# A change to a kernel

A Trainium2 kernel in raw Bass. Each change is traced through the code before it is run; then its result is given, and at the end why.

## The inputs

From the reference program:

~~~python
D_MODEL = 1024
BATCH = 1
SEQ = 256
DEPTH = 2
MIX_WIDTH = D_MODEL
GDN_HEADS = 4
GDN_HEAD_DIM = 128
GDN_WIDTH = GDN_HEADS * GDN_HEAD_DIM
GDN_CONV = 4
GDN_CHUNK = 64
NSA_HEADS = 8
NSA_KV_HEADS = 2
NSA_HEAD_DIM = 64
NSA_WIDTH = NSA_HEADS * NSA_HEAD_DIM
NSA_KV_WIDTH = NSA_KV_HEADS * NSA_HEAD_DIM
CMP_LEN = 32
CMP_STRIDE = 16
CMP_HIDDEN = 2 * NSA_HEAD_DIM
SEL_BLOCK = 64
N_SELECT = 16
WINDOW = 512
Q_BLOCK = 128
ROPE_THETA = 500000.0
ROT_DIM = NSA_HEAD_DIM // 4
D_FF = 2816
N_ADA = 9
NORM_EPS = 1e-6
IN_SIZES = (3 * GDN_WIDTH, GDN_WIDTH, GDN_HEADS, GDN_HEADS,
            NSA_WIDTH, NSA_KV_WIDTH, NSA_KV_WIDTH, NSA_KV_WIDTH,
            NSA_KV_WIDTH, NSA_KV_WIDTH, NSA_KV_WIDTH, 3 * NSA_HEADS)
IN_WIDTH = sum(IN_SIZES)
N_MIXERS = 2
N_META = 16
BLOCK = 128
EPS = 1e-6
NEG_INF = -1e30
FOX_HEADS = 16
FOX_HEAD_DIM = D_MODEL // FOX_HEADS
FOX_IN = 3 * D_MODEL + FOX_HEADS
FOX_FORGET_BIAS = 2.0
HG_HEADS = 8
HG_KEY_DIM = 128
N_GROUPS = 4
TOP_K = 2
def setup_inputs(seed=0):
    out = dict(first_inputs(seed))
    for name, value in second_inputs(seed + 1).items():
        if name != "x":
            out[name + "_2"] = value
    return out
def setup_inputs(seed=0):
    import zlib
    import numpy as np
    out = dict(_drawn_inputs(seed))
    spreads = {}
    factors = {'norm_g': 2.789,
     'gdn_norm_g': 5.031,
     'cmp_pe_k': 4.696,
     'nsa_norm_g': 4.081,
     'fox_norm_2': 3.613,
     'fox_b_f_2': 2.75,
     'fox_q_norm_2': 4.021,
     'fox_k_norm_2': 7.068,
     'hg_norm_2': 3.996,
     'hg_b_f_2': 64.0,
     'hg_lb_logits_2': 2.976,
     'hg_o_norm_2': 14.468,
     'moe_b_grp_2': 23.765,
     'moe_b_rt_2': 16.221,
     'moe_norm_2': 6.003}
    for name, (base, spread) in spreads.items():
        noise = np.random.default_rng([zlib.crc32(name.encode()), seed]).standard_normal(out[name].shape)
        drawn = base * np.exp(spread * noise) if base else spread * noise
        out[name] = jnp.asarray(drawn.astype(out[name].dtype))
    for name, factor in factors.items():
        out[name] = (out[name] * factor).astype(out[name].dtype)
    return out
~~~

## The kernel

This version passes the check below. Parts that the changes do not touch are left out, as marked.

~~~python
import itertools
from contextlib import ExitStack
import numpy as np
import concourse.bass as bass
from concourse import mybir
P = 128
D = 1024
KC = D // P
T1 = 256
META = 16
T2 = T1 + META
DEPTH = 2
# ... lines 13 to 17 left out
W = 64
SLOTS = 2 * T2
# ... lines 20 to 25 left out
RING = 8
# ... lines 27 to 29 left out
KT2 = ((0, META), (META, P), (META + P, P))
# ... lines 31 to 33 left out
HI_RING = 6
# ... lines 35 to 45 left out
CONST, NCONST = layout([("ident", P), ("ones", P), ("invf", 1), ("eps", 1), ("upper", P), ("negrow", T2), ("strict", P),
# ... lines 47 to 55 left out
def stage_list():
    out = [("ada", 0, 0, ADA_FIRST)]
    for l in range(DEPTH):
        out += [("ffn", l, 0), ("mix", l), ("ffn", l, 1)]
    return out + [("final",), ("fox",), ("moe", 0), ("hg",), ("moe", 1)]
# ... lines 61 to 77 left out
    return range(first, first + MIX_ADA[l][p]) if p < 6 else ()
def share_slab(l, i, step):
    return 2 + 3 * step + share_past(l, i, step) + (3 if step + 1 < FFN_STEPS else 1)
FFN_STEPS = F // STEP
# ... lines 82 to 87 stand in the diff
        if st[0] == "ada":
            out += [("ada", st[1], s) for s in range(st[2], st[3])]
        elif st[0] == "ffn":
            out += [("gate", st[1], st[2], 0, "pe"), ("up", st[1], st[2], 0, "pe")]
            for s in range(FFN_STEPS):
# ... lines 93 to 96 left out
                out += [("ada", layer, i) for i in range(lo, hi)]
        elif st[0] == "mix":
            for p, i in enumerate(MIX_ORDER):
                out += [("cmpw", st[1], s, "pe") for s in range(2)] if p == 8 else []
                out += [("mixin", st[1], i, "pe")] + [("ada", st[1], n) for n in mix_share(st[1], p)]
# ... lines 102 to 107 left out
        elif st[0] == "moe":
# ... lines 109 to 118 left out
HG_CUT = META + P
# ... lines 120 to 127 left out
def fox_work(n):
    return [(w[0], int(w[1:])) for w in FOX_FILL.get(n, ())]
# ... lines 130 to 139 left out
def releases(plan):
    count = dict(up_done=0, y_done=0, ada_sum=0, proj_done=0, xu=0, xd=0)
    out = []
    for s in plan:
# ... lines 144 to 153 left out
        elif s[0] == "edown":
            name, n = "xd", 1
# ... lines 156 to 162 left out
        elif s[0] == "ada":
# ... lines 164 to 169 left out
def slab_jobs(s):
    return {"mixin": (2, 2, 3, 3, 2, 2, 6, 6, 2, 2, 2, 3, 3, 2), "cmpw": (1, 4), "mixout": (18, 2, 2, 2), "foxout": (10, 2, 2, 2), "hgout": (10, 2, 2, 2),
            "foxin": (2,) * 8 + (3,) * 4,
            "hgin": (2,) * 8 + (3,) * 4 + (2,) * 4}.get(s[0], (2,) * 4)[s[-2]]
def stage_jobs(st):
# ... lines 175 to 196 left out
    elif st[0] == "hg":
        out += [("hq", c, c // 2, c % 2 * P, "act") for c in range(2 * KC)]
        value = lambda t: [("hv", (i, t), 8 + i, 0, "act") for i in range(4)]
        gate = lambda c0: [("hgate", c, 12 + c // 2, c % 2 * P, "act") for c in range(c0, c0 + 4)]
        out += value(0) + value(1) + gate(0) + value(2) + gate(4)
# ... lines 202 to 205 left out
def job_table(stages):
    jobs, read, n = [], [], {"act": 0, "dve": 0}
    for st in stages:
        for j in stage_jobs(st):
            n[j[4]] += 1
            jobs.append(j)
            read.append(("proj_" + j[4], n[j[4]]))
    return jobs, read
def norm_bank(stages, q):
    return 0 if stages[q - 1][0] in ("ada", "ffn") else 7
def x_written(stages):
    out, steps, jobs, dve_jobs, h = [("x_in", 16)], 0, 0, 0, 0
    for st in stages:
        h += KC if st[0] != "ada" else 0
        if st[0] == "ffn":
            steps += FFN_STEPS
            out.append(("y_added", KC * (steps // FFN_STEPS)))
        elif st[0] == "moe":
            out.append(("moe_x", MOE_ADDS * (st[1] + 1)))
        elif st[0] in ("mix", "fox", "hg"):
# ... lines 226 to 236 left out
def slab_array(s, a):
    k = s[0]
    part = lambda w, i, at=0: rows(w[:, at + i * COLS:at + (i + 1) * COLS], KC)
    if k == "ada":
# ... lines 241 to 271 left out
def vec_pack(a):
    two = lambda v: np.concatenate([v, v]).reshape(P, 1)
    conv = a["gdn_conv_w"].reshape(DEPTH * 4 * 12, P)
    parts = {
        "c": cols(a["c"][0], KC), "ada_b": cols(a["ada_b"], DEPTH * NADA), "norm_g": cols(a["norm_g"], DEPTH * 3 * KC),
        "final_g": cols(a["final_norm_g"], KC), "conv": conv.T, "gdn_g": a["gdn_norm_g"].T,
        "nsa_g": np.concatenate([two(a["nsa_norm_g"][l]) for l in range(DEPTH)], axis=1),
        "fox_g": cols(a["fox_norm_2"], KC), "qg": two(a["fox_q_norm_2"][0]), "kg": two(a["fox_k_norm_2"][0]),
# ... lines 280 to 291 left out
def const_pack():
    r = np.arange(P)
    q, k = r[:, None], r[None, :]
    out = {"ident": np.eye(P), "ones": np.ones((P, P)), "upper": q <= k, "strict": k < q, "blk64": q // 64 == k // 64}
# ... lines 296 to 333 left out
class Marks:
# ... lines 335 to 341 left out
    def value(self, engine, key):
        return self.noted[engine][key] if self.noted else 1
def build(nc, ap, stages, marks):
    plan = slab_plan(stages)
    free, arrive = releases(plan), arrivals(plan)
    with ExitStack() as ctx:
        sb = lambda name, shape, dt=F32: ctx.enter_context(nc.sbuf_tensor(name, shape, dt))
# ... lines 349 to 356 left out
        sq = sb("sq", [P, KC, T2])
        hid = sb("hid", [P, 2, 2, T2])
# ... lines 359 to 364 left out
        ps = ctx.enter_context(nc.psum_tensor("ps", [P, 8, 512], F32))
        col = lambda name, i=0, n=1: vec[:, VEC[name][0] + i:VEC[name][0] + i + n]
        cst = lambda name, i=0, n=P: const[:, CONST[name][0] + i:CONST[name][0] + i + n]
        ident, ones, upper = cst("ident"), cst("ones"), cst("upper")
# ... lines 369 to 378 left out
        aside = [v.rearrange("p (k n) -> p k n", k=2) for v in
                 (sq.rearrange("p k n -> p (k n)")[:, 0:SLAB], view(21264, SLAB))]
        s = {n: sem(n) for n in (
            "consts", "tables_in", "x_in", "meta_in", "pos_in", "cond_ready", "cond_rows", "cond_wide", "table_ready", "act_chain", "dve_chain",
            "sq_ready", "ss_ready", "rstd_ready", "h_mul", "h_ready", "ada_sum", "w_hi", "w_lo",
            "h_hi", "h_lo",
            "up_done", "silu_done", "hid_done", "y_done", "y_added", "aside_in", "proj_done", "proj_act",
            "proj_dve", "rope_ready", "out_done", "pe_step", "act_step", "dve_step",
            "xu", "xd", "moe_x",
            *(f"{n}{l}" for l in range(2) for n in ("gb_in", "gb_ps", "gb_ready", "gated", "d_up", "d_silu", "d_hid",
                                                    "d_y", "dense_pe", "dense_act", "dense_dve",
                                                    "sparse_pe", "sparse_act", "sparse_dve")))}
        slot_loaded = [sem(f"slot{i}_loaded") for i in range(RING)]
        def slab_here(eng, i):
            slot, value = arrive[i]
            eng.wait_ge(slot_loaded[slot], value)
# ... lines 395 to 402 left out
        def _(sp):
            sp.dma_start(vec[:, 0:VEC_EARLY], ap["vec"][:, 0:VEC_EARLY]).then_inc(s["consts"], 16)
            sp.dma_start(const[:, 0:CONST_EARLY], ap["const"][:, 0:CONST_EARLY]).then_inc(s["consts"], 16)
            sp.dma_start(x[:, :, META:T2], ap["xT"].rearrange("p (k n) -> p k n", k=KC)).then_inc(s["x_in"], 16)
            def load_tables():
                sp.dma_start(x[:, :, 0:META], ap["metaT"].rearrange("p (k n) -> p k n", k=KC)).then_inc(s["meta_in"], 16)
                sp.dma_start(arena[:, 0:T1].bitcast(I32), ap["pos"]).then_inc(s["pos_in"], 16)
                sp.dma_start(vec[:, VEC_EARLY:], ap["vec"][:, VEC_EARLY:]).then_inc(s["tables_in"], 16)
                sp.dma_start(const[:, CONST_EARLY:], ap["const"][:, CONST_EARLY:]).then_inc(s["tables_in"], 16)
            def load(i):
                if i >= RING:
                    name, value = free[i - RING]
                    sp.wait_ge(s[name], value)
                if paired(plan, i):
                    name, value = free[i + 1 - RING]
                    sp.wait_ge(s[name], value)
                    both = ap["slabs"][i:i + 2].rearrange("n p w -> (n p w)").rearrange("(p w) -> p w", p=P)
                    sp.dma_start(ring[:, i % RING:i % RING + 2, :].rearrange("p n w -> p (n w)"), both)\
# ... lines 421 to 423 left out
                sp.dma_start(ring[:, i % RING, 0:w], ap["slabs"][i, :, 0:w]).then_inc(slot_loaded[i % RING], 16)
            edges = list(itertools.accumulate(len(slab_plan([st])) for st in stages))
            moe_at = {at - 6 * NE + 2 + RING: q for q, (at, st) in enumerate(zip(edges, stages)) if st[0] == "moe"}
            for i in range(len(plan)):
                if i in moe_at:
                    q = moe_at[i]
                    sp.wait_ge(s["ss_ready"], sum(r[0] != "ada" for r in stages[:q + 1]))
                    for hh in range(2):
                        sp.dma_start(aside[hh].rearrange("p k n -> p (k n)"), ap["aside"][2 * stages[q][1] + hh])\
                            .then_inc(s["aside_in"], 16)
                if not (i and paired(plan, i - 1)):
                    load(i)
# ... lines 436 to 444 stand in the diff
            def mark(ins, *key):
                marks.put(name(engine), key)
                ins.then_inc(s[name(engine)], 1)
            def await_(other, *key):
                eng.wait_ge(s[name(other)], marks.value(name(other), key))
            return mark, await_
        jobs, job_read = job_table(stages)
# ... lines 452 to 457 stand in the diff
        blocks = [slice(32 * b, 32 * b + 32) for b in range(4)]
        KCMP, HC, VCMP, CB = SMALL + 264, 11108, 11168, 11296
        VB, KBE, KD, DECT, LL, QE, TT, OT, NW, STATE, VN = (11300, 12324, 13348, 14372, 15396, 16420, 17444, 18468,
                                                           19492, 20004, 20516)
# ... lines 462 to 474 left out
        nsa_out = hid.rearrange("p a b n -> p (a b n)")[:, 0:2 * 4 * P].rearrange("p (i n) -> p i n", i=2)
# ... lines 476 to 478 left out
        def taken(eng, q, *key):
            name, value = job_read[job_at[q] + mix_jobs.index(key)]
            eng.wait_ge(s[name], value)
        before = lambda q, e: sum(j[4] == e for j in jobs[:job_at[q]])
# ... lines 483 to 523 left out
        XE, PM, PRQ, ROWS, HTOK, XS, SILE, HTE, HIDE, YSB, GE, GTMP = (2620, 3644, 5276, 5470, 6560, 9632, 14496, 15008,
# ... lines 525 to 529 left out
        POSQ, SLOT, SLQ, GATE = GBC, RT + 392, RT + 398, RT + 404
# ... lines 531 to 533 left out
        def up_at(e, k, hh):
            return (4 * e if e < 2 else 8 + 6 * (e - 2)) + 2 * k + hh
        def down_at(e, hh):
            return (6 + 6 * e if e + 1 < NE else 6 * NE - 4) + hh
# ... lines 538 to 547 left out
        def split_seq(q, st):
            return [i for i in split_slabs if slab_at[q] <= i < slab_at[q + 1]] if st[0] == "ffn" else []
        def norm_of(st):
            if st[0] == "ffn" or st[0] == "mix":
# ... lines 552 to 554 left out
            name, at = {"final": ("final_g", 0), "fox": ("fox_g", 0), "hg": ("hg_g", 0)}.get(st[0], ("moe_g", None))
# ... lines 556 to 559 left out
        def sum_slab(eng, i):
            _, l, at = plan[i]
            slab_here(eng, i)
            wt = ring[:, i % RING, :].rearrange("p (f k) -> p f k", f=2)
# ... lines 564 to 570 left out
        def _(pe):
            trip = [None]
            def w(name, value, per_trip):
                pe.wait_ge(s[name], value if trip[0] is None else trip[0] * per_trip + value)
# ... lines 575 to 578 left out
            def run_jobs(q, st, lo, hi, slab, job, rhs=h, h_at=None, behind=False):
                n = T1 if st[0] == "mix" else T2
                seen = None
                for i, (kind, idx, sl, c0, _) in list(enumerate(stage_jobs(st)))[lo:hi]:
# ... lines 583 to 593 left out
                    wt = slab_view(nth_slab(st, slab, sl))
                    if kind == "cmp":
                        wt = slab_view(nth_slab(st, slab, sl), 16)
# ... lines 597 to 632 left out
                    elif kind in ("vtok", "gba", "fv", "hv"):
# ... lines 634 to 636 left out
                        if kind == "gba":
                            wt = ring[:, nth_slab(st, slab, sl) % RING, 0:KC * 32].rearrange("p (k n) -> p k n", k=KC)
# ... lines 639 to 653 left out
            def pe_l2(q, l, idx, b):
                if idx % 2 == 0:
                    await_("act", q, "sq", idx // 2)
# ... lines 657 to 921 left out
            def hg_scan(q, st, slab, job):
# ... lines 923 to 1001 left out
                for p in range(2):
                    await_("act", q, "hosq", 1 + p)
                    for c in range(4):
                        mm = nc.tensor.matmul(ps[:, p, c * P:(c + 1) * P], ones, sq[:, 4 * p + c, HG_CUT:T2], start=True,
# ... lines 1006 to 1016 left out
            def keep_clock(b, n):
                for _ in range(n):
                    nc.tensor.matmul(bank(b, T2), ident, h[:, 0, 0:T2], start=True, stop=True)
            def unread(b, n):
                for _ in range(n):
                    nc.tensor.matmul(bank(b, T1), ident, const[:, 0:T1], start=True, stop=True)
            def sort_tokens(q, l):
# ... lines 1024 to 1026 left out
                for u in range(3):
                    un = KT2[u][1]
                    mm = nc.tensor.matmul(ps[:, 7, 0:NE], ones[0:un], m3[0:un, u], start=(u == 0), stop=(u == 2))
                mark(mm, q, "count")
                for u in range(3):
                    un = KT2[u][1]
                    for t in range(u, 3):
                        mm = nc.tensor.matmul(ps[:, 6, NE * t:NE * t + NE], (upper if u == t else ones)[0:un], m3[0:un, u],
# ... lines 1035 to 1043 left out
            def gather(q, half, mark_at, wait_at, banks, ks=range(KC)):
                hi, lo, pm = part(HTOK, 3, D), part(HTLO, 3, D), part(PM, 3, SLOTS)
                for four in (ks[0:4], ks[4:]):
                    for t, (at, size) in enumerate(KT2):
                        wait_at("dve", q, "pm", half, t)
                        for k in four:
                            if t == 0:
                                wait_at("dve", q, "lo", 2 + 3 * (k // 4))
                            for w, rows_of in enumerate((hi, lo)):
                                mm = nc.tensor.matmul(bank(banks[k - ks[0]], T2), rows_of[0:size, t, k * P:(k + 1) * P],
                                                      pm[0:size, t, half * T2:(half + 1) * T2], start=(t == 0 and w == 0),
                                                      stop=(t == 2 and w == 1))
                            if t == 2:
                                mark_at(mm, q, "xs", half, k)
            def slot_rows(q):
                await_("dve", q, "gates")
                for t, (at, size) in enumerate(KT2):
                    for v, c in enumerate((SLQ, SLQ + 1, GATE, GATE + 1)):
                        value = view(c + 2 * t, 1)[0:size].to_broadcast([size, P])
                        mm = nc.tensor.matmul(ps[:, 4 + v, at:at + size], value, ident[0:size, 0:size],
                                              start=True, stop=True)
                return mm
            def sparse_pe(q, l, slab):
                mark2, await2 = stepper("pe", l)
                xe, hte, hide = view(XE, 2, KC, W), view(HTE, 2, 2 * P), view(HIDE, 2, 2, P)
                xs = view(XS, KC, SLOTS + W)
                ysb, ge = view(YSB, 2, 512), view(GE, 2, T2)
                def up_part(e, k):
                    if e == 0:
                        await_("act", q, "xs", 0, 4 * k + 3)
                    elif k == 0:
                        await2("act", "xe", e)
                        if e >= 2:
                            await2("dve", "hte", e - 2)
                    for hh in range(2):
                        slab_here(pe, slab + up_at(e, k, hh))
                    for c in range(4):
                        rows_of = xe[:, e % 2, 4 * k + c] if e else xs[:, 4 * k + c, 0:W]
                        for hh in range(2):
                            wt = slab_view(slab + up_at(e, k, hh), 4)
                            mm = nc.tensor.matmul(ps[W * hh:W * hh + W, e % 2, :], rows_of, wt[:, c],
                                                  start=(k == 0 and c == 0), stop=(k == 1 and c == 3))
                    mm.then_inc(s["xu"], 1)
                def turn(e):
                    await2("dve", "hte", e)
                    if e:
                        await2("dve", "hide", e - 1)
# ... lines 1091 to 1093 left out
                def down_part(e):
                    await2("dve", "hide", e)
                    if e:
                        await2("act", "ysb", e - 1)
                    for hh in range(2):
                        if e:
                            slab_here(pe, slab + down_at(e, hh))
                            wt = slab_view(slab + down_at(e, hh), 2)
                        else:
                            pe.wait_ge(s["aside_in"], 32 * (l + 1))
                            wt = aside[hh]
                        for j in range(2):
                            for dh in range(2):
                                mm = nc.tensor.matmul(ps[W * dh:W * dh + W, 3, :], hide[:, e % 2, j, W * hh:W * hh + W],
                                                      wt[:, j, 512 * dh:512 * dh + 512], start=(hh == 0 and j == 0),
# ... lines 1109 to 1116 stand in the diff
                        n = 8 * e + 2 * i
                        if n >= 4:
                            pe.wait_ge(s["moe_x"], MOE_ADDS * l + 2 * (n - 2))
                        for dh in range(2):
                            rows64 = slice(W * dh, W * dh + W)
                            mm = nc.tensor.matmul(ps[:, 4 + 2 * (i % 2) + dh, 0:T2], ysb[rows64, e % 2, i * P:(i + 1) * P],
                                                  ge[rows64, e % 2], start=True, stop=True)
                        mark2(mm, "add", e, i)
                up_part(0, 0)
                up_part(0, 1)
                mark2(slot_rows(q), "rows")
                for e in range(NE):
# ... lines 1129 to 1148 stand in the diff
                for k in range(KC):
                    pe.wait_ge(s["h_mul"], h_at + k + 1)
                    mm = nc.tensor.matmul(ps[0:36, 4, 0:T2], wr[:, k], h[:, k, 0:T2], start=(k == 0), stop=(k == KC - 1))
                mark(mm, q, "lgt")
                token_rows(q, 0)
                await_("act", q, "lgt")
                for t, at in enumerate((0, META, META + P)):
# ... lines 1156 to 1160 left out
            def dense_pe(q, l, slab):
                steps = 2 * NE
                mark2, await2 = stepper("pe", l, "dense")
                def up(k):
                    ex, hh = divmod(k, 2)
                    for f in range(2):
# ... lines 1167 to 1169 left out
                        for j, b in ((0, 0), (1, 2)):
                            for kk in range(2):
                                i = slab + up_at(ex, kk, hh)
                                if f == 0 and j == 0:
                                    slab_in(i)
                                wt = slab_view(i, 4)
                                for c in range(4):
                                    at = j * STEP + f * P
                                    mm = nc.tensor.matmul(bank(b + f, T2), wt[:, c, at:at + P], h[:, 4 * kk + c, 0:T2],
                                                          start=(kk == 0 and c == 0), stop=(kk == 1 and c == 3))
                        if hh and f:
# ... lines 1181 to 1183 left out
                def down(k):
                    ex, hh = divmod(k, 2)
                    i = slab + down_at(ex, hh)
                    wt = slab_view(i, 2) if ex else aside[hh]
                    w(f"d_hid{l}", 2 * k + 2, 16)
                    if ex:
# ... lines 1190 to 1202 stand in the diff
                        w(f"gb_ready{l}", e, 4)
                    nc.tensor.matmul(bank(6, T2), ones[0:NE], view(GSEL, 2, T2)[0:NE, e % 2], start=True, stop=True)\
                        .then_inc(s[f"gb_ps{l}"], 1)
                def step(k):
# ... lines 1207 to 1211 left out
                for k in range(4, KC):
                    await_("act", q, "xs", 0, k)
                await2("dve", "gt")
# ... lines 1215 to 1234 left out
                with pe.Else():
                    sparse_pe(q, l, slab)
            summed = [0] * (len(stages) + 1)
            norms_before = [sum(r[0] != "ada" for r in stages[:q]) for q in range(len(stages) + 1)]
# ... lines 1239 to 1247 stand in the diff
            def ss_behind(q, c):
                if c % 2 and c >= 3 and q < len(stages):
                    ss_pair(q, (c - 3) // 2)
            def spread_cond():
# ... lines 1252 to 1260 left out
            def up_split(t, i, n, first=False, h_at=None):
                for f in range(2):
# ... lines 1263 to 1265 left out
                    for j in range(2):
# ... lines 1267 to 1269 left out
                        cols = slice(f * P, (f + 1) * P)
# ... lines 1271 to 1276 left out
            def down_split(q, t, i, n, a):
# ... lines 1278 to 1280 left out
                for d in range(KC):
                    cols = slice(d * P, (d + 1) * P)
# ... lines 1283 to 1291 left out
            for q, st in enumerate(stages):
                slab = slab_at[q]
                if st[0] == "ada":
                    spread_cond()
                    for pair in range(4):
                        ss_pair(q + 1, pair)
                    continue
                n, _, shift = norm_of(st)
                for pair in range(summed[q], 4):
                    ss_pair(q, pair)
# ... lines 1302 to 1305 left out
                if st[0] == "ffn":
# ... lines 1307 to 1381 left out
        def _(act):
            chain = [0]
            trip = [None]
            def w(name, value, per_trip):
                act.wait_ge(s[name], value if trip[0] is None else trip[0] * per_trip + value)
# ... lines 1387 to 1390 left out
            def split_hi(i):
                m = split_at[i]
                slab_here(act, i)
                if m >= HI_RING:
                    name, value = free[split_slabs[m - HI_RING]]
                    act.wait_ge(s[name], value)
# ... lines 1397 to 1417 left out
            def mix_task(q, st, i):
# ... lines 1419 to 1422 left out
                if kind in ("qkv", "z"):
                    act.wait_ge(s["proj_done"], j + 1)
                    dst = view(QI, 12, T1 + 3)[:, idx, 3:] if kind == "qkv" else view(ZS, 4, T1)[:, idx]
                    nc.scalar.copy(dst, bank(b, T1)).then_inc(s["proj_act"], 1)
# ... lines 1427 to 1606 left out
            def hg_act(q, job, st):
# ... lines 1608 to 1701 left out
                for p in range(2):
                    await_("pe", q, "hon", 1 + p)
                    v = sq[:, 4 * p:4 * p + 4, HG_CUT:T2]
# ... lines 1705 to 1708 left out
            def take_sorted(q, half, mark_at, wait_at, banks, ks=range(KC)):
                xs = view(XS, KC, SLOTS + W)
                for k in ks:
                    wait_at("pe", q, "xs", half, k)
                    if half == 1 and k == 0:
                        await_("dve", q, "xpad")
                    mark_at(nc.scalar.copy(xs[:, k, half * T2:(half + 1) * T2], bank(banks[k - ks[0]], T2)), q, "xs", half, k)
            def sparse_act(q, l):
                mark2, await2 = stepper("act", l)
# ... lines 1718 to 1724 left out
                def silu_e(e):
                    act.wait_ge(s["xu"], 2 * NE * l + 2 * e + 2)
                    if e >= 2:
                        await2("dve", "hte", e - 2)
                    mark2(nc.scalar.activation(sile[:, e % 2], ps[:, e % 2, 0:STEP], ACT.Silu), "sile", e)
                def take_y(e):
                    act.wait_ge(s["xd"], 2 * NE * l + 2 * e + 2)
                    if e >= 2:
                        await2("pe", "add", e - 2, 3)
                    mark2(nc.scalar.copy(ysb[:, e % 2], ps[:, 3, :]), "ysb", e)
                await_("act", q, "xs", 0, KC - 1)
                gather(1)
                silu_e(0)
                for e in range(NE):
                    if 2 <= e and e + 1 < NE:
                        silu_e(e + 1)
                    if e == 2:
                        take_sorted(q, 1, mark2, await2, (4, 5, 6, 7), PIECES[2])
                        await2("act", q, "xs", 1, KC - 1)
                    if e + 2 < NE:
                        gather(e + 2)
                    if e < 2:
                        silu_e(e + 1)
                        take_sorted(q, 1, mark2, await2, (4, 5, 6, 7), PIECES[e])
                    take_y(e)
            def route(q, l):
# ... lines 1751 to 1760 left out
                await_("dve", q, "pair")
                mark(nc.scalar.activation(view(PAIR, 3), view(PAIR, 3), ACT.Exp), q, "pair")
            def dense_act(q, l):
                steps = 2 * NE
                mark2, await2 = stepper("act", l, "dense")
                def gates(e):
                    w(f"gb_ps{l}", e + 1, 4)
                    nc.scalar.copy(view(GBC, 2, T2)[:, e % 2], bank(6, T2)).then_inc(s[f"gb_ready{l}"], 1)
                def step(k):
# ... lines 1770 to 1773 left out
                    for f in range(2):
# ... lines 1775 to 1781 left out
                        nc.scalar.activation(sil[:, f, 0:T2], bank(f, T2), ACT.Silu).then_inc(s[f"d_silu{l}"], 1)
                await2("pe", "gt")
# ... lines 1784 to 1801 left out
                    sparse_act(q, l)
            def norm_root(q, n_norm, n):
                if stages[q][0] == "fox":
                    act.wait_ge(s["meta_in"], 16)
# ... lines 1806 to 1814 stand in the diff
            def shifted(st, n_h, n, shift):
                for k in range(KC):
                    act.wait_ge(s["h_mul"], n_h + k + 1)
                    if st[0] == "ffn":
# ... lines 1819 to 1833 left out
            for q, st in enumerate(stages):
                slab = slab_at[q]
                if st[0] == "ada":
# ... lines 1837 to 1842 left out
                if stages[q - 1][0] != "ada":
                    norm_root(q, n_norm, n)
                first = stages[q - 1][0] == "ada"
# ... lines 1846 to 1854 left out
                if st[0] == "ffn":
# ... lines 1856 to 1870 left out
                elif st[0] == "mix":
# ... lines 1872 to 1874 left out
                    def evict(i):
# ... lines 1876 to 1881 left out
                        nc.scalar.copy(dst, bank((job + i) % 4, T1)).then_inc(s["proj_act"], 1)
# ... lines 1883 to 1944 left out
        def _(dve):
            chain = [0]
            trip = [None]
            def w(name, value, per_trip):
                dve.wait_ge(s[name], value if trip[0] is None else trip[0] * per_trip + value)
# ... lines 1950 to 1981 left out
            def y_out(q, st, job, first, n):
                for c in range(KC):
                    dve.wait_ge(s["proj_done"], job + first + c + 1)
                    n = P if st[0] in ("hg", "mix") else n
                    src, xd = bank((job + first + c) % 4, n), x[:, c, T2 - n:T2]
# ... lines 1987 to 1992 left out
            def gdn_gates(q, l):
                ba, u8, sp, na = view(SMALL, 2, 32), view(SMALL + 184, 2, 4), view(SMALL + 192, 2, 4), view(SMALL + 204, 2, 4)
# ... lines 1995 to 1999 left out
                mark(nc.vector.scalar_tensor_tensor(out=sp, in0=u8, scalar=0.0, in1=na, op0=ALU.max, op1=ALU.add), q, "sp")
                await_("dve", q, "sp")
# ... lines 2002 to 2093 left out
            def y_half(q, st, job, lo, hi):
                for c in range(lo, hi):
                    dve.wait_ge(s["proj_done"], job + 45 + c + 1)
                    xd = x[:, c, T2 - T1:T2]
                    nc.vector.scalar_tensor_tensor(out=xd, in0=bank(4 + c % 2, T1), scalar=gate_col(st[1], 1, c), in1=xd,
                                                   op0=ALU.mult, op1=ALU.add).then_inc(s["proj_dve"], 1)
            def gdn(q, l, job):
# ... lines 2101 to 2178 left out
                for t in range(2):
# ... lines 2180 to 2187 left out
                    for c in {0: range(3), 1: range(3, KC)}[t]:
                        dve.wait_ge(s["proj_done"], job + 53 + c + 1)
                        xd = x[:, c, META:META + P]
                        nc.vector.scalar_tensor_tensor(out=xd, in0=ps[:, (7, 5)[c % 2], 0:P], scalar=gate_col(l, 1, c), in1=xd,
                                                       op0=ALU.mult, op1=ALU.add).then_inc(s["proj_dve"], 1)
            def nsa_rope(q, l):
                nqk, tmp = view(NQK, 7, T1), view(RTMP, 2, T1)
                for b in range(4):
                    m = 2 if b < 3 else 1
                    two = lambda t: t.rearrange("p (a n) -> p a n", a=1).to_broadcast([P, m, T1])
# ... lines 2198 to 2289 left out
            def fox_in(q, job, d):
                i = job + fox_job(d)
                dve.wait_ge(s["proj_done"], i + 1)
                nc.vector.tensor_copy(fox_chunk(d), bank(i % 2, T2)).then_inc(s["proj_dve"], 1)
            def fox_half(q, job, c):
                i = job + 28 + c
                dve.wait_ge(s["proj_done"], i + 1)
                nc.vector.tensor_tensor(x[:, c], bank(i % 2, T2), x[:, c], ALU.add).then_inc(s["proj_dve"], 1)
# ... lines 2298 to 2334 left out
            def hg_dve(q, job):
# ... lines 2336 to 2448 left out
                for p, (cs, ts) in enumerate(((slice(0, 8), slice(0, HG_CUT)), (slice(0, 4), slice(HG_CUT, T2)),
                                              (slice(4, 8), slice(HG_CUT, T2)))):
                    await_("act", q, "hon", p)
                    mark(nc.vector.scalar_tensor_tensor(out=ho[:, cs, ts], in0=ho[:, cs, ts], scalar=col("hg_og"),
                                                        in1=sq[:, cs, ts], op0=ALU.mult, op1=ALU.mult), q, "hon", p)
# ... lines 2454 to 2458 left out
            def low_rows(q, g):
# ... lines 2460 to 2462 left out
                cut = slice(4 * half * P, 4 * (half + 1) * P)
# ... lines 2464 to 2475 left out
            def sort_tokens(q, l):
# ... lines 2477 to 2485 left out
                mark(nc.vector.tensor_tensor_scan(starts, ones[:, 0:NE], cnt, 0.0, ALU.mult, ALU.add), q, "ends")
# ... lines 2487 to 2509 left out
                pair, gate = view(PAIR, 3), view(GATE, 3, 2)
                await_("act", q, "gexp")
                mark(nc.vector.tensor_reduce(view(GSUM, 3), view(GEXP, 3, 4), X_AXIS, ALU.add), q, "gsum")
                await_("act", q, "pair")
                await_("dve", q, "gsum")
                mark(nc.vector.scalar_tensor_tensor(out=view(GDEN, 3), in0=pair, scalar=1.0, in1=view(GSUM, 3),
# ... lines 2516 to 2519 left out
                mark(nc.vector.tensor_tensor(gate[:, :, 1], gate[:, :, 0], pair, ALU.mult), q, "gates")
                place(q, 1)
                mark(nc.vector.memset(view(XS, KC, SLOTS + W)[:, :, SLOTS:], 0.0), q, "xpad")
            def sparse_dve(q, l):
                mark2, await2 = stepper("dve", l)
                sile, hte, hide = view(SILE, 2, 2 * P), view(HTE, 2, 2 * P), view(HIDE, 2, 2 * P)
                ge, tmp, rows4 = view(GE, 2, T2), view(GTMP, 2, T2), view(ROWS, 4, T2)
                def hidden_e(e):
                    await2("act", "sile", e)
                    if e >= 2:
                        await2("pe", "turn", e - 2)
                    mark2(nc.vector.tensor_tensor(hte[:, e % 2], ps[:, e % 2, STEP:2 * STEP], sile[:, e % 2], ALU.mult),
                          "hte", e)
                def take_turn(e):
                    await2("pe", "turn", e)
                    if e >= 2:
                        dve.wait_ge(s["xd"], 2 * NE * l + 2 * (e - 1))
                    mark2(nc.vector.tensor_copy(hide[:, e % 2], ps[:, 2, 0:2 * P]), "hide", e)
                def gate_rows(e):
                    if e:
                        await2("dve", "ge", e - 1)
# ... lines 2541 to 2544 left out
                    if e >= 2:
                        await2("pe", "add", e - 2, 3)
                    await2("dve", "gtmp", e, 1)
                    mark2(nc.vector.tensor_tensor(ge[:, e % 2], tmp[:, 0], tmp[:, 1], ALU.add), "ge", e)
# ... lines 2549 to 2571 stand in the diff
                rev = cst("rev", PER_GROUP - n, n).rearrange("p (a n) -> p a n", a=1).to_broadcast([P, 3, n])
                mark(nc.vector.tensor_reduce(top, values, X_AXIS, ALU.max), q, name + "max")
                await_("dve", q, name + "max")
                mark(nc.vector.tensor_tensor(cand, values, wide(top), ALU.is_equal), q, name + "eq")
# ... lines 2576 to 2581 left out
            def route(q, l):
# ... lines 2583 to 2605 left out
                mark(nc.vector.tensor_tensor(view(PAIR, 3), view(EMAX2, 3), view(EMAX1, 3), ALU.subtract), q, "pair")
# ... lines 2607 to 2615 left out
            def dense_dve(q, l):
# ... lines 2617 to 2623 left out
                def gated(k):
                    par = k % 2
                    w(f"gb_ready{l}", k // 2 + 1, 4)
                    for f in range(2):
                        u = 2 * k + f
                        w(f"d_silu{l}", u + 1, 16)
                        nc.vector.tensor_tensor(hid[:, par, f, 0:T2], bank(2 + f, T2), sil[:, f, 0:T2], ALU.mult)\
                            .then_inc(s[f"gated{l}"], 1)
                        w(f"gated{l}", 2 * k + f + 1, 16)
                        nc.vector.tensor_tensor(hid[:, par, f, 0:T2], hid[:, par, f, 0:T2],
# ... lines 2634 to 2647 stand in the diff
                            select_gates((k + 1) // 2 + 1)
                        gated(k + 1)
                    dense_add(k)
                mark2, await2 = stepper("dve", l, "dense")
# ... lines 2652 to 2655 left out
                await2("dve", "og")
# ... lines 2657 to 2680 left out
            def norm(n_norm, n_h, n, scale, shift, out, last):
                if last is not None:
                    for name, value in last:
                        dve.wait_ge(s[name], value)
# ... lines 2685 to 2689 left out
            def split_lo(i):
                dve.wait_ge(s["w_hi"], split_at[i] + 1)
                wt = slab_view(i)
                nc.vector.tensor_tensor(low_view(i), wt, hi_slab(i).bitcast(F32), ALU.subtract)\
                    .then_inc(s["w_lo"], 1)
            def hidden_split(t, n):
                for f in range(2):
                    u = 2 * t + f
                    v, v_hi = hid[:, t % 2, f, 0:n], hid_hi[:, t % 2, f]
# ... lines 2699 to 2713 left out
            def y_add(t, n, gate):
                for d in range(KC):
                    if d % 2 == 0:
                        dve.wait_ge(s["y_done"], KC * t + d + 2)
                    xd = x[:, d, T2 - n:T2]
                    ins = nc.vector.scalar_tensor_tensor(out=xd, in0=ps[:, 3 + d // 2, d % 2 * T1:d % 2 * T1 + n],
                                                         scalar=gate(d), in1=xd, op0=ALU.mult, op1=ALU.add)
# ... lines 2721 to 2745 left out
            for q, st in enumerate(stages):
                if st[0] == "ada":
# ... lines 2748 to 2876 left out
def kernel(**inputs):
    import concourse.bacc as bacc
    from concourse.bass_utils import run_bass_kernel_spmd
    stages = stage_list()
    arrays = host_arrays({k: np.asarray(v) for k, v in inputs.items()}, stages)
    noted = None
    for _ in range(2):
# ... lines 2884 to 2886 left out
        ap["outT"] = nc.dram_tensor("outT", (P, KC * T1), F32, kind="ExternalOutput").ap()
# ... lines 2888 to 2892 left out
~~~

## The check

Each version is built for the chip and then run in the instruction-level simulator with its race detector on. The run must end, and the outputs must be finite and agree with the reference within bounds. A version can fail by a data race, a semaphore race, a deadlock, NaN or inf, wrong values, a read of memory that it has not written, or a refusal by the build. The simulator fills memory that was never written with NaN and refuses most reads of bytes that still belong to an earlier tile.

## Change 1, to the kernel above

~~~diff
--- before.py
+++ after.py
@@ -82,6 +82,8 @@
 GATHER_BANKS = (6, 7, 0, 1, 2, 3, 4, 5)
 PIECES = (range(0, 3), range(3, 6), range(6, KC))
 MOE_ADDS = 2 * KC * NE
+MOE_LEFT = (6, 4, 2, 0)
+MOE_ORDER = (0, 4, 1, 5, 2, 6, 3, 7)
 def slab_plan(stages):
     out = []
     for st in stages:
@@ -436,9 +438,12 @@
                 if i == RING + 1:
                     load_tables()
             name, value = x_written(stages)[-1]
-            sp.wait_ge(s[name], value)
-            sp.dma_start(ap["outT"].rearrange("p (k n) -> p k n", k=KC), x[:, :, META:T2]).then_inc(s["out_done"], 16)
-            sp.wait_ge(s["out_done"], 16)
+            for i in range(4):
+                sp.wait_ge(s[name], value - MOE_LEFT[i])
+                two = slice(i, i + 5, 4)
+                sp.dma_start(ap["outT"].rearrange("p (k n) -> p k n", k=KC)[:, two], x[:, two, META:T2])\
+                    .then_inc(s["out_done"], 16)
+            sp.wait_ge(s["out_done"], 64)
         def stepper(engine, l=None, path="sparse"):
             eng = {"pe": nc.tensor, "act": nc.scalar, "dve": nc.vector}[engine]
             name = (lambda e: e + "_step") if l is None else (lambda e: f"{path}_{e}{l}")
@@ -452,6 +457,7 @@
         written = x_written(stages)
         bank = lambda i, n=512: ps[:, i, 0:n]
         xs = lambda n: x[:, :, T2 - n:T2]
+        square_pair = lambda q, i: slice(i, i + 5, 4) if stages[q - 1][0] == "moe" else slice(2 * i, 2 * i + 2)
         QI, QO, ZS, NQK, VC, KC2, VT, SMALL = 0, 3108, 6180, 7204, 8996, 9252, 10276, 10788
         UU, PC, LOW, DDC, UC, TC = 0, 1024, 1536, 2048, 2304, 2560
         low_at = lambda lev: view(LOW + 256 * (lev % 2), 8, 32)
@@ -1109,8 +1115,8 @@
                                                       stop=(hh == 1 and j == 1))
                         mm.then_inc(s["xd"], 1)
                 def combine(e):
-                    if e < 2:
-                        await2("act", q, "xs", 1, PIECES[e + 1][-1])
+                    if e < 3:
+                        await2("act", q, "xs", 1, PIECES[e][-1])
                     await2("act", "ysb", e)
                     await2("dve", "ge", e)
                     for i in range(4):
@@ -1129,20 +1135,18 @@
                     if e + 1 < NE:
                         up_part(e + 1, 0)
                     turn(e)
+                    if e:
+                        combine(e - 1)
                     if e + 1 < NE:
                         up_part(e + 1, 1)
                     if e < 3:
                         if e == 0:
                             await2("dve", "rows")
-                        elif e == 1:
-                            await2("act", q, "xs", 1, PIECES[0][-1])
                         else:
-                            pe.wait_ge(s["moe_x"], MOE_ADDS * l + 2 * KC)
+                            pe.wait_ge(s["moe_x"], MOE_ADDS * l + 2 * KC * e)
                         gather(q, 1, mark2, lambda engine, *key: (await2 if engine == "act" else await_)(engine, *key),
                                (4, 5, 6, 7), PIECES[e])
                     down_part(e)
-                    if e:
-                        combine(e - 1)
                 combine(NE - 1)
             def route(q, l, h_at):
                 wr = col("wr", l * KC * 36, KC * 36).rearrange("p (k n) -> p k n", k=KC)
@@ -1190,13 +1194,13 @@
                         slab_in(i)
                     else:
                         pe.wait_ge(s["aside_in"], 32 * (l + 1))
-                    for d in range(KC):
-                        if KC * k + d >= 2:
-                            w("moe_x", MOE_ADDS * l + KC * k + d - 1, 8 * KC)
+                    for i, d in enumerate(MOE_ORDER):
+                        if KC * k + i >= 2:
+                            w("moe_x", MOE_ADDS * l + KC * k + i - 1, 8 * KC)
                         for f in range(2):
-                            mm = nc.tensor.matmul(bank(4 + d % 2, T2), wt[:, f, d * P:(d + 1) * P], hid[:, hh, f, 0:T2],
+                            mm = nc.tensor.matmul(bank(4 + i % 2, T2), wt[:, f, d * P:(d + 1) * P], hid[:, hh, f, 0:T2],
                                                   start=(f == 0), stop=(f == 1))
-                        mm.then_inc(s[f"d_y{l}" if d < KC - 1 else "xd"], 1)
+                        mm.then_inc(s[f"d_y{l}" if i < KC - 1 else "xd"], 1)
                 def spread_gates(e):
                     w(f"gb_in{l}", e + 1, 4)
                     if e:
@@ -1239,9 +1243,10 @@
             def ss_pair(q, pair):
                 n, nb = norm_of(stages[q])[0], norms_before[q]
                 pe.wait_ge(s["sq_ready"], 4 * nb + pair + 1)
-                for k in (2 * pair, 2 * pair + 1):
-                    mm = nc.tensor.matmul(bank(norm_bank(stages, q), n), ones, sq[:, k, 0:n], start=(k == 0),
-                                          stop=(k == KC - 1))
+                two = sq[:, square_pair(q, pair), 0:n]
+                for k in range(2):
+                    mm = nc.tensor.matmul(bank(norm_bank(stages, q), n), ones, two[:, k], start=(pair == 0 and k == 0),
+                                          stop=(pair == 3 and k == 1))
                 if pair == 3:
                     mm.then_inc(s["ss_ready"], 1)
                 summed[q] = pair + 1
@@ -1806,9 +1811,10 @@
                 name, value = written[q]
                 nc.scalar.preload_act_table_set("natural_log_exp_and_others")
                 for i in range(4):
-                    act.wait_ge(s[name], value if name in ("moe_x", "x_in") else value - 6 + 2 * i)
-                    nc.scalar.activation(sq[:, 2 * i:2 * i + 2, 0:n], x[:, 2 * i:2 * i + 2, T2 - n:T2], ACT.Square)\
-                        .then_inc(s["sq_ready"], 1)
+                    left = {"moe_x": MOE_LEFT[i], "x_in": 0}.get(name, 6 - 2 * i)
+                    act.wait_ge(s[name], value - left)
+                    two = square_pair(q, i)
+                    nc.scalar.activation(sq[:, two, 0:n], x[:, two, T2 - n:T2], ACT.Square).then_inc(s["sq_ready"], 1)
                 act.wait_ge(s["ss_ready"], n_norm + 1)
                 link(nc.scalar.activation(rstd[:, 0:n], bank(norm_bank(stages, q), n), ACT.Ln, scale=1.0 / D, bias=eps))
                 nc.scalar.activation(rstd[:, 0:n], rstd[:, 0:n], ACT.Exp, scale=-0.5).then_inc(s["rstd_ready"], 1)
@@ -2549,23 +2555,21 @@
                 def add(e):
                     for i in range(4):
                         await2("pe", "add", e, i)
-                        for dh in range(2):
-                            d = 4 * dh + i
-                            if e:
-                                dve.wait_ge(s["moe_x"], MOE_ADDS * l + 2 * (8 * (e - 1) + 2 * i + dh + 1))
-                            nc.vector.tensor_tensor(x[:, d], ps[:, 4 + 2 * (i % 2) + dh, 0:T2], x[:, d], ALU.add)\
-                                .then_inc(s["moe_x"], 2)
+                        if e:
+                            dve.wait_ge(s["moe_x"], MOE_ADDS * l + 2 * (8 * (e - 1) + 2 * i + 2))
+                        two, b = x[:, i:i + 5:4], 4 + 2 * (i % 2)
+                        nc.vector.tensor_tensor(two, ps[:, b:b + 2, 0:T2], two, ALU.add).then_inc(s["moe_x"], 4)
                 await2("pe", "rows")
                 mark2(nc.vector.tensor_copy(view(ROWS, 4, T2), ps[:, 4:8, 0:T2]), "rows")
                 await2("dve", "rows")
                 hidden_e(0)
                 for e in range(NE):
                     take_turn(e)
+                    if e:
+                        add(e - 1)
                     gate_rows(e)
                     if e + 1 < NE:
                         hidden_e(e + 1)
-                    if e:
-                        add(e - 1)
                 add(NE - 1)
             def first_of(q, name, values, top, cand, index, onehot, n):
                 wide = lambda v: v.rearrange("p (t a) -> p t a", a=1).to_broadcast([P, 3, n])
@@ -2634,14 +2638,14 @@
                                                 view(GBC, 2, T2)[:, k // 2 % 2], ALU.mult)\
                             .then_inc(s[f"d_hid{l}"], 1)
                 def dense_add(k):
-                    for d in range(KC):
-                        if d < KC - 1:
-                            w(f"d_y{l}", (KC - 1) * k + d + 1, 8 * (KC - 1))
+                    for i, d in enumerate(MOE_ORDER):
+                        if i < KC - 1:
+                            w(f"d_y{l}", (KC - 1) * k + i + 1, 8 * (KC - 1))
                         else:
                             w("xd", 2 * NE * l + k + 1, 8)
                         if k:
-                            w("moe_x", MOE_ADDS * l + KC * (k - 1) + d + 1, 8 * KC)
-                        nc.vector.tensor_tensor(x[:, d], bank(4 + d % 2, T2), x[:, d], ALU.add).then_inc(s["moe_x"], 1)
+                            w("moe_x", MOE_ADDS * l + KC * (k - 1) + i + 1, 8 * KC)
+                        nc.vector.tensor_tensor(x[:, d], bank(4 + i % 2, T2), x[:, d], ALU.add).then_inc(s["moe_x"], 1)
                 def step(k):
                     if k + 1 < steps:
                         if (k + 1) % 2 == 0 and (k + 1) // 2 + 1 < NE:
~~~

### Trace

1. The diff, hunk by hunk.
- Adds `MOE_LEFT = (6, 4, 2, 0)` and `MOE_ORDER = (0, 4, 1, 5, 2, 6, 3, 7)`.
- SP: the output leaves in four DMAs of chunk pairs (i, i+4), with waits on `moe_x` and then `out_done` 64.
- `square_pair`: chunks (i, i+4) after a moe stage, else (2i, 2i+1).
- `combine`: the `xs` wait uses `PIECES[e]` for e < 3.
- `sparse_pe`: `combine(e - 1)` moves to just after `turn(e)`; the gather waits change (banks 4 to 7).
- `dense_pe` and `dense_add`: chunk order, banks 4 and 5, `d_y`, `xd`, `moe_x`.
- `ss_pair` and `norm_root`: pair slices, start/stop flags, and earlier waits on `moe_x`.
- `sparse_dve`: one `add` covers two banks and two chunks and increments by 4; it moves before `gate_rows`.

2. Output DMAs. `slice(i, i + 5, 4)` gives 0,4 / 1,5 / 2,6 / 3,7; the last stop is 8 = KC, so it stays in bounds. Four DMAs of 16 make 64, matching the wait. Sparse: the last expert's adds bring `moe_x` to total-12, -8, -4 and 0. Waits at total-6, -4, -2 and 0 are met after add 2, add 2, add 3 and add 3, so each pair is finished before it is read. Dense: steps of 1 in MOE_ORDER finish pair i at total-(6-2i), exactly the wait. The output reads are covered.

3. Is the merged add legal and correctly mapped? `two, b = x[:, i:i + 5:4], 4 + 2 * (i % 2)` pairs bank b+dh with chunk 4·dh+i, as the matmul to `ps[:, 4 + 2 * (i % 2) + dh, 0:T2]` wrote it. Both operands are [128, 2, 272]. Only one tensor input is in PSUM, and the PSUM page of the Trainium skill allows VectorE one. Increments are 4·4 = 16 per expert, which agrees with MOE_ADDS = 2·KC·NE. For e = 1, i = 0 the DVE wait is 2·(0+2) = 4, the same pair's previous add. The mapping holds.

4. Does `combine` reuse its banks safely? It keeps `n = 8 * e + 2 * i` and waits for 2·(n-2). e=0, i=2: 4, meaning add 0 has drained banks 4,5. i=3: 8, meaning add 1 has drained 6,7. e=1, i=0: 12, meaning add 2 has drained 4,5. Each wait still lands on a step of 4, so reuse within the expert loop is ordered.

5. Can the moved calls deadlock? First trip: PE runs `up_part(1,0)`, `turn(0)`, `up_part(1,1)`, gather of piece 0, `down_part(0)`. ACT runs `silu_e(1)` on `xu` 4, takes piece 0, then `take_y(0)` on `xd` 2; all of that is issued. Trip 1: `combine(0)` needs piece 0, `ysb` 0 and `ge` 0, all produced by trip 0. DVE does `take_turn(1)` after `turn(1)`, then `add(0)`. The PE gather waits 2·KC·1 = 16, all of add(0), before reusing banks 4 to 6. Then DVE runs `gate_rows(1)` and `hidden_e(2)`, which needs `sile` 2, from `up_part(2,1)`, already issued after `combine(0)`. Trip 2: the gather waits 32, supplied by `add(1)`; ACT takes piece 2 after `silu_e(3)`, and `up_part(3,1)` precedes that gather. Last trip: `combine(NE-1)` and `add(NE-1)` follow the last `down_part`. No cycle appears.

6. Do the removed gather waits leave a hole? At e=1 the old wait on piece 0 now sits inside `combine(0)`; at e=2 piece 1 is awaited inside `combine(1)`. Piece 2 is awaited by `combine(2)` before it writes banks 4 and 5. All three sit ahead of the reuse on PE's queue.

7. Dense path. PE's index i and DVE's index i run in the same order over `MOE_ORDER`; banks are 4 + i%2 on both sides. The PE wait KC·k+i-1 is the add that read that bank two places earlier. Seven `d_y` and one `xd` per step are kept. Closed.

8. `square_pair` agreement. ACT and PE both call it with the same q, so both take (i, i+4) after moe and (2i, 2i+1) elsewhere. The start flag is at pair 0, k 0, and stop at pair 3, k 1: one accumulation group. stages[-1] would be met only at q = 0, which is "ada" and issues `ss_pair(q + 1, pair)`. All eight chunks are summed once.

9. What does starting the squares early do to the norm bank? Formerly ACT waited for the whole `value` when the name was `moe_x`. Now `act.wait_ge(s[name], value - left)` with left = 6 for pair 0. After ("moe", 0) comes ("hg",), and `norm_bank` gives 7, because `stages[q - 1][0]` is neither "ada" nor "ffn". So `ss_pair` writes `bank(7)`.

10. Who still uses bank 7 then? In the sparse path the last add has i = 3, b = 4 + 2·1 = 6, and reads `ps[:, 6:8, 0:T2]`, banks 6 and 7. At total-4 only the adds up to add 2 are known complete. ACT is released for pair 0 by total-6, met at total-4, and for pair 1 by total-4. It squares chunks 0,4 and increments `sq_ready`. PE then has only `pe.wait_ge(s["sq_ready"], 4 * nb + pair + 1)` before a `start=True` matmul into bank 7. DVE's add 3 raises `moe_x` to total, and nothing printed makes PE or pair 0 wait for it.

11. Could another line order them? `combine(NE - 1)` precedes `ss_pair` on PE, but its wait for i=3 asks for 2·(n-2) with n = 8(NE-1)+6, total-8, before its own write. It says nothing about DVE's later read. The norm loop `for pair in range(summed[q], 4): ss_pair(q, pair)` adds no wait. The tail of the moe stage on PE is among the left-out lines. The printed waits leave the pair-0 matmul and the read of bank 7 unordered. The PSUM page says a TensorE write and a VectorE read of one bank and quadrant at once raise a collision; an early overwrite would also lose chunk 7's contribution. Full-height operands touch every quadrant.

12. Does the dense path share this? Its adds use banks 4 and 5, with bank 6 for gates, so no add reads bank 7 there. The exposure needs the sparse branch in ("moe", 0); the printed lines do not settle which one the inputs take. The final stage ("moe", 1) has no following norm.

13. Weighing. Counts, bank reuse inside the loop, pair mapping and progress all hold. The fault is the early norm sum: PE's write to bank 7 against DVE's last sparse add reading banks 6 and 7, ordered before by the full `moe_x` wait and now by nothing printed. A race report is forecast; the remaining doubt is the branch taken and the omitted PE lines.

Verdict before the run: it fails with a data race (chance of passing: 17 in 100).

### Result

The version failed with a data race.

~~~text
PsumBankConflict: PSUM bank conflict (core 0): PE WRITE(ps) and the earlier DVE READ(ps) both use PSUM bank 7, partitions 0-31, and nothing orders them: the earlier instruction is DVE instruction #2253 and engine PE is only synchronized with DVE instructions through #2252.
Prior Instruction I-29993 : DVE TensorTensor out=[dt.float32@x_set+816:[[2176, 128], [1088, 2], [1, 272]]] in=[dt.float32@ps_set+3072:[[4096, 128], [512, 2], [1, 272]], dt.float32@x_set+816:[[2176, 128], [1088, 2], [1, 272]]] op=AluOpType.add  update:S[moe_x]+=4
Current Instruction I-15417 :  PE Matmult wait:S[sq_ready]>=37 out=[dt.float32@ps_set+3584:[[4096, 128], [1, 272]]] in=[dt.float32@sq_set:[[2176, 128], [1, 272]], dt.float32@constants_set+128:[[2008, 128], [1, 128]]] start_tensor_calc=True stop_tensor_calc=False tile_size=(128, 128) tile_position=(0, 0) 
~~~

## Trying a fix

Steps 9 to 11 found it. DVE #2253 is the `add` of i = 3: `ps_set+3072` with two banks is banks 6 and 7, chunks 3 and 7. PE's matmul at `ps_set+3584` is bank 7, pair 0 of `ss_pair`, held only by `sq_ready` 37. PE needs `moe_x` at its full count.

~~~diff
--- before.py
+++ after.py
@@ -1243,4 +1243,7 @@
             def ss_pair(q, pair):
                 n, nb = norm_of(stages[q])[0], norms_before[q]
+                if pair == 0 and stages[q - 1][0] == "moe":
+                    name, value = written[q]
+                    pe.wait_ge(s[name], value)
                 pe.wait_ge(s["sq_ready"], 4 * nb + pair + 1)
                 two = sq[:, square_pair(q, pair), 0:n]
~~~

`written[q]` is the pair `norm_root` already uses, here `moe_x` at its total. Once PE sees it, the last read of bank 7 has ended, while ACT still squares finished pairs early. DVE's last add needs only matmuls issued before this wait, so no cycle arises. The dense branch reaches the same total. The four output DMAs come after the reported point, so a fault there could still be hidden, though their counts agree. Chance of passing: 88 in 100.

The patched version passed the check.

The run confirms that ordering PE behind the last `add` removes the report, and nothing later in the check failed; the patched version was not run on a chip. The patch cures the fault: the early squares stay, but the norm sums no longer overlap the last adds. In the dense branch, whose adds read banks 4 and 5, this wait is more than bank 7 needs. A norm bank that the adds leave free would be another place to mend.

## Why change 1 failed

The deciding rule is the Trainium skill's PSUM page: a TensorE write and a VectorE read of one bank and quadrant must be ordered. Before the change, ACT's wait for all of `value` ahead of pair 0 covered the last read. There a collision is an error with wrong reads, so a run on a chip could return wrong data and an error status if the two overlap; this was not run on a chip.

The trace in hindsight. Steps 9 to 11 decided it, and they hold. So do the recounts: add 2 leaves `moe_x` at total-4, which meets total-6, and the last `combine` wait is 16·(NE-1) + 8 = total-8. Step 11 rested partly on left-out PE lines at the end of the moe stage, and step 12 left the branch open. The message settles both: the pair is unordered, and the add over two banks belongs to the sparse path. The patched version passed, so the checks of counts and progress in steps 2 to 8 met no contradiction.

To carry over. When a full-count wait is relaxed so that a consumer starts after part of a stage, list every PSUM bank that the next engine in the chain will write and check it against the producer instructions still outstanding, since the old wait may also have protected a bank that the consumer's own operands never touch.
